# SSD mixer: the token-tile-0 to token-tile-1 part of the decay product is factored at token 127 into two per-head vectors and one matmul per group

A Trainium2 kernel in raw Bass, reviewed for correctness before it was run.

## The reference

~~~python
import math
import jax
import jax.numpy as jnp
from jax import lax
import numpy as np
D_MODEL = 1024
BATCH = 1
SEQ = 256
DEPTH = 1
N_ATTN_HEADS = 8
HEAD_DIM = 64
D_ATTN = N_ATTN_HEADS * HEAD_DIM
ROT_DIM = HEAD_DIM // 4
ROPE_THETA = 500000.0
MOBA_BLOCK = 256
MOBA_TOPK = 3
MOBA_Q_CHUNK = 32
N_SSM_HEADS = 16
SSM_HEAD_DIM = 64
D_SSM = N_SSM_HEADS * SSM_HEAD_DIM
SSM_GROUPS = 2
SSM_HEADS_PER_GROUP = N_SSM_HEADS // SSM_GROUPS
D_STATE = 128
CONV_K = 4
SSD_CHUNK = 256
D_CONV = D_SSM + 2 * SSM_GROUPS * D_STATE
DT_MIN = 0.001
DT_MAX = 0.1
D_MIX = D_ATTN + D_SSM
D_IN_PROJ = 3 * D_ATTN + D_SSM + D_CONV + N_SSM_HEADS
SPLIT_POINTS = (D_ATTN, 2 * D_ATTN, 3 * D_ATTN, 3 * D_ATTN + D_SSM, 3 * D_ATTN + D_SSM + D_CONV)
D_FF = 2816
FFN_RESIDUAL_WEIGHT = 0.5
EPS = 1e-6
kernel_name = "hymba_moba_ssd_macaron_layer"
def rms_norm(x, w):
    xf = x.astype(jnp.float32)
    y = xf * lax.rsqrt(jnp.mean(xf * xf, axis=-1, keepdims=True) + EPS)
    return (y * w.astype(jnp.float32)).astype(x.dtype)
def swiglu(h, w1, w3, w2):
    return (jax.nn.silu(h @ w1) * (h @ w3)) @ w2
def pad_seq(t, axis, multiple):
    pad = (-t.shape[axis]) % multiple
    widths = [(0, 0)] * t.ndim
    widths[axis] = (0, pad)
    return jnp.pad(t, widths)
def rotary_tables(seq_len):
    inv_freq = ROPE_THETA ** (-jnp.arange(0, ROT_DIM, 2, dtype=jnp.float32) / ROT_DIM)
    ang = jnp.arange(seq_len, dtype=jnp.float32)[:, None] * inv_freq[None, :]
    return jnp.cos(ang), jnp.sin(ang)
def partial_rotary(t, cos, sin):
    half = ROT_DIM // 2
    tf = t[..., :ROT_DIM].astype(jnp.float32)
    r1, r2 = tf[..., :half], tf[..., half:]
    rot = jnp.concatenate([r1 * cos - r2 * sin, r2 * cos + r1 * sin], axis=-1)
    return jnp.concatenate([rot.astype(t.dtype), t[..., ROT_DIM:]], axis=-1)
def moba_attention(q, k, v):
    Bn, Hn, S, Dh = q.shape
    q, k, v = (pad_seq(t, 2, MOBA_BLOCK) for t in (q, k, v))
    S_pad = q.shape[2]
    nb = S_pad // MOBA_BLOCK
    topk = min(MOBA_TOPK, nb)
    kb = k.reshape(Bn, Hn, nb, MOBA_BLOCK, Dh)
    vb = v.reshape(Bn, Hn, nb, MOBA_BLOCK, Dh)
    k_mean = jnp.mean(kb.astype(jnp.float32), axis=3)
    n_chunks = S_pad // MOBA_Q_CHUNK
    q_chunks = jnp.moveaxis(q.reshape(Bn, Hn, n_chunks, MOBA_Q_CHUNK, Dh), 2, 0)
    b_idx = jnp.arange(Bn)[:, None, None, None]
    h_idx = jnp.arange(Hn)[None, :, None, None]
    scale = Dh ** -0.5
    L = MOBA_BLOCK
    def one_chunk(args):
        q_c, c = args
        q_pos = c * MOBA_Q_CHUNK + jnp.arange(MOBA_Q_CHUNK)
        own = (c * MOBA_Q_CHUNK) // MOBA_BLOCK
        gate = jnp.einsum('bhqd,bhnd->bhqn', q_c.astype(jnp.float32), k_mean)
        fully_past = jnp.arange(nb) < own
        gate = jnp.where(fully_past, gate, -jnp.inf)
        top_val, top_idx = lax.top_k(gate, topk)
        valid = jnp.isfinite(top_val)
        k_sel = kb[b_idx, h_idx, top_idx]
        v_sel = vb[b_idx, h_idx, top_idx]
        s_sel = jnp.einsum('bhqd,bhqjld->bhqjl', q_c, k_sel).astype(jnp.float32) * scale
        s_sel = jnp.where(valid[..., None], s_sel, -jnp.inf).reshape(Bn, Hn, MOBA_Q_CHUNK, topk * L)
        k_own = lax.dynamic_index_in_dim(kb, own, axis=2, keepdims=False)
        v_own = lax.dynamic_index_in_dim(vb, own, axis=2, keepdims=False)
        s_own = jnp.einsum('bhqd,bhld->bhql', q_c, k_own).astype(jnp.float32) * scale
        k_pos = own * MOBA_BLOCK + jnp.arange(MOBA_BLOCK)
        s_own = jnp.where(k_pos[None, :] <= q_pos[:, None], s_own, -jnp.inf)
        p = jax.nn.softmax(jnp.concatenate([s_sel, s_own], axis=-1), axis=-1).astype(v.dtype)
        p_sel = p[..., :topk * L].reshape(Bn, Hn, MOBA_Q_CHUNK, topk, L)
        p_own = p[..., topk * L:]
        return (jnp.einsum('bhqjl,bhqjld->bhqd', p_sel, v_sel)
                + jnp.einsum('bhql,bhld->bhqd', p_own, v_own))
    out = lax.map(one_chunk, (q_chunks, jnp.arange(n_chunks)))
    out = jnp.moveaxis(out, 0, 2).reshape(Bn, Hn, S_pad, Dh)
    return out[:, :, :S]
def causal_depthwise_conv(u, w, b):
    C = u.shape[-1]
    y = lax.conv_general_dilated(u, w[:, None, :].astype(u.dtype), window_strides=(1,),
                                 padding=[(CONV_K - 1, 0)],
                                 dimension_numbers=('NWC', 'WIO', 'NWC'),
                                 feature_group_count=C)
    return y + b
def segsum(a):
    T = a.shape[-1]
    cs = jnp.cumsum(a, axis=-1)
    diff = cs[..., :, None] - cs[..., None, :]
    mask = jnp.tril(jnp.ones((T, T), dtype=bool))
    return jnp.where(mask, diff, -jnp.inf)
def ssd_mixer(z, xBC, dt_raw, conv_w, conv_b, dt_bias, A_log, D_skip, norm_w):
    Bn, S, _ = xBC.shape
    G, R, P, N, Lc = SSM_GROUPS, SSM_HEADS_PER_GROUP, SSM_HEAD_DIM, D_STATE, SSD_CHUNK
    xBC = jax.nn.silu(causal_depthwise_conv(xBC, conv_w, conv_b))
    xs, Bm, Cm = jnp.split(xBC, (D_SSM, D_SSM + G * N), axis=-1)
    dt = jax.nn.softplus(dt_raw.astype(jnp.float32) + dt_bias.astype(jnp.float32))
    A = -jnp.exp(A_log.astype(jnp.float32)).reshape(G, R)
    xs, Bm, Cm, dt = (pad_seq(t, 1, Lc) for t in (xs, Bm, Cm, dt))
    S_pad = xs.shape[1]
    nc = S_pad // Lc
    X = xs.reshape(Bn, nc, Lc, G, R, P)
    Bc = Bm.reshape(Bn, nc, Lc, G, N)
    Cc = Cm.reshape(Bn, nc, Lc, G, N)
    dtc = dt.reshape(Bn, nc, Lc, G, R)
    a = jnp.transpose(dtc * A, (0, 3, 4, 1, 2))
    a_cs = jnp.cumsum(a, axis=-1)
    Xdt = X * dtc[..., None]
    decay_in = jnp.exp(segsum(a))
    CB = jnp.einsum('bclgn,bcsgn->bgcls', Cc, Bc)
    y_diag = jnp.einsum('bgrcls,bcsgrp->bclgrp', CB[:, :, None] * decay_in, Xdt)
    decay_states = jnp.exp(a_cs[..., -1:] - a_cs)
    states = jnp.einsum('bclgn,bgrcl,bclgrp->bcgrpn', Bc, decay_states, Xdt)
    states = jnp.concatenate([jnp.zeros_like(states[:, :1]), states], axis=1)
    a_last = jnp.pad(a_cs[..., -1], ((0, 0), (0, 0), (0, 0), (1, 0)))
    decay_chunk = jnp.exp(segsum(a_last))
    states = jnp.einsum('bgrzc,bcgrpn->bzgrpn', decay_chunk, states)[:, :-1]
    y_off = jnp.einsum('bclgn,bcgrpn,bgrcl->bclgrp', Cc, states, jnp.exp(a_cs))
    y = y_diag + y_off + X * D_skip.astype(jnp.float32).reshape(G, R)[:, :, None]
    y = y.reshape(Bn, S_pad, D_SSM)[:, :S]
    y = y * jax.nn.silu(z.astype(jnp.float32))
    y = rms_norm(y.reshape(Bn, S, G, D_SSM // G), norm_w.reshape(G, D_SSM // G))
    return y.reshape(Bn, S, D_SSM).astype(z.dtype)
def setup_inputs(seed: int = 0) -> dict:
    key = jax.random.key(seed)
    ks = jax.random.split(key, 20)
    f32 = jnp.float32
    def normal(k, shape, scale):
        return jax.random.normal(k, shape, f32) * scale
    def gain(k, shape):
        return 1.0 + 0.02 * jax.random.normal(k, shape, f32)
    dt_init = jnp.exp(jax.random.uniform(ks[9], (DEPTH, N_SSM_HEADS), f32,
                                         math.log(DT_MIN), math.log(DT_MAX)))
    return {
        "x": normal(ks[0], (BATCH, SEQ, D_MODEL), 1.0),
        "ffn1_norm": gain(ks[1], (DEPTH, D_MODEL)),
        "ffn1_w1": normal(ks[2], (DEPTH, D_MODEL, D_FF), D_MODEL ** -0.5),
        "ffn1_w3": normal(ks[3], (DEPTH, D_MODEL, D_FF), D_MODEL ** -0.5),
        "ffn1_w2": normal(ks[4], (DEPTH, D_FF, D_MODEL), D_FF ** -0.5),
        "mix_norm": gain(ks[5], (DEPTH, D_MODEL)),
        "w_in": normal(ks[6], (DEPTH, D_MODEL, D_IN_PROJ), D_MODEL ** -0.5),
        "conv_w": normal(ks[7], (DEPTH, CONV_K, D_CONV), CONV_K ** -0.5),
        "conv_b": normal(ks[8], (DEPTH, D_CONV), 0.01),
        "dt_bias": dt_init + jnp.log(-jnp.expm1(-dt_init)),
        "A_log": jnp.log(jax.random.uniform(ks[10], (DEPTH, N_SSM_HEADS), f32, 1.0, 16.0)),
        "D_skip": 1.0 + 0.1 * jax.random.normal(ks[11], (DEPTH, N_SSM_HEADS), f32),
        "attn_out_norm": gain(ks[12], (DEPTH, D_ATTN)),
        "ssd_out_norm": gain(ks[13], (DEPTH, D_SSM)),
        "w_out": normal(ks[14], (DEPTH, D_MIX, D_MODEL), D_MIX ** -0.5),
        "ffn2_norm": gain(ks[15], (DEPTH, D_MODEL)),
        "ffn2_w1": normal(ks[16], (DEPTH, D_MODEL, D_FF), D_MODEL ** -0.5),
        "ffn2_w3": normal(ks[17], (DEPTH, D_MODEL, D_FF), D_MODEL ** -0.5),
        "ffn2_w2": normal(ks[18], (DEPTH, D_FF, D_MODEL), D_FF ** -0.5),
        "final_norm": gain(ks[19], (D_MODEL,)),
    }
def reference(x, ffn1_norm, ffn1_w1, ffn1_w3, ffn1_w2, mix_norm, w_in, conv_w, conv_b,
              dt_bias, A_log, D_skip, attn_out_norm, ssd_out_norm, w_out,
              ffn2_norm, ffn2_w1, ffn2_w3, ffn2_w2, final_norm):
    Bn, S, _ = x.shape
    cos, sin = rotary_tables(S)
    def heads(t):
        return t.reshape(Bn, S, N_ATTN_HEADS, HEAD_DIM).transpose(0, 2, 1, 3)
    for l in range(DEPTH):
        h = rms_norm(x, ffn1_norm[l])
        x = x + FFN_RESIDUAL_WEIGHT * swiglu(h, ffn1_w1[l], ffn1_w3[l], ffn1_w2[l])
        h = rms_norm(x, mix_norm[l])
        proj = h @ w_in[l]
        q, k, v, z, xBC, dt_raw = jnp.split(proj, SPLIT_POINTS, axis=-1)
        attn = moba_attention(partial_rotary(heads(q), cos, sin),
                              partial_rotary(heads(k), cos, sin), heads(v))
        attn = rms_norm(attn.transpose(0, 2, 1, 3).reshape(Bn, S, D_ATTN), attn_out_norm[l])
        ssd = ssd_mixer(z, xBC, dt_raw, conv_w[l], conv_b[l], dt_bias[l], A_log[l],
                        D_skip[l], ssd_out_norm[l])
        x = x + jnp.concatenate([attn, ssd], axis=-1) @ w_out[l]
        h = rms_norm(x, ffn2_norm[l])
        x = x + FFN_RESIDUAL_WEIGHT * swiglu(h, ffn2_w1[l], ffn2_w3[l], ffn2_w2[l])
    return rms_norm(x, final_norm)
_drawn_inputs = setup_inputs
def setup_inputs(seed=0):
    import zlib
    import numpy as np
    out = dict(_drawn_inputs(seed))
    spreads = {}
    factors = {'ffn1_norm': 4.797,
     'conv_b': 7.336,
     'attn_out_norm': 6.924,
     'ssd_out_norm': 4.88,
     'ffn2_norm': 8.0,
     'final_norm': 2.846}
    for name, (base, spread) in spreads.items():
        noise = np.random.default_rng([zlib.crc32(name.encode()), seed]).standard_normal(out[name].shape)
        drawn = base * np.exp(spread * noise) if base else spread * noise
        out[name] = jnp.asarray(drawn.astype(out[name].dtype))
    for name, factor in factors.items():
        out[name] = (out[name] * factor).astype(out[name].dtype)
    return out
~~~

## The kernel before

This version passed the check below.

Parts that the change does not touch are left out, as marked.

~~~python
from contextlib import ExitStack
import numpy as np
import concourse.bass as bass
from concourse import mybir
P = 128
SEQ, D, F = 256, 1024, 2816
TT = SEQ // P
KD = D // P
HEADS, HD, ROT = 8, 64, 16
D_ATTN = HEADS * HD
SH, SP_, GROUPS = 16, 64, 2
D_SSM = SH * SP_
N_STATE, TAPS = 128, 4
D_CONV = D_SSM + 2 * GROUPS * N_STATE
D_IN = 3 * D_ATTN + D_SSM + D_CONV + SH
D_MIX = D_ATTN + D_SSM
CT = D_CONV // P
EPS = 1e-6
THETA = 500000.0
MASKED = -(2.0 ** 99)
RAW_SLOTS, HALF_SLOTS = 3, 6
HALF = 1024
FT = F // P
FI = FT // 2
WIDE_FROM = 2
DOWN_ORDER = (1, 2, 4, 6, 5, 7, 3)
DOWN_PARTS = (4, 5, 5, 7)
PAIRS = FI - 1
LAST_PAIR = FI - 1
MIX_UNIT0 = 3 * FI
CONV_ORDER = (8, 9, 10, 11, 0, 1, 2, 3, 4, 5, 6, 7)
CHUNKS = ("z0", "q", "k", "z1", "v")
M_CHUNK = {"z0": 0, "q": 16, "k": 20, "z1": 24, "v": 28}
M_CONV, M_OUT = 4, 32
CHUNK_COL = {"q": 0, "k": D_ATTN, "v": 2 * D_ATTN, "z0": 3 * D_ATTN, "z1": 3 * D_ATTN + 512}
OUT_ROWS = (4, 5, 6, 7, 8, 9, 10, 11, 0, 1, 2, 3)
MIX_HALVES = 12 + 4 * len(CHUNKS) + 12
MIX_UNITS = MIX_HALVES // 2
MIX_HALF0 = 4 * FI
MIX_SLOT = (4, 3, 2, 5, 0, 1)
FFN_SLOT = ((0, 1, 3, 5), (0, 1, 2, 5))
SPLIT_LEFT, SPLIT_REST = 4, (2, 3)
# ... lines 43 to 46 left out
P_BANK = {1: 4, 2: 0, 3: 1, 4: 2, 5: 5, 6: 6, 7: 7}
GU_BANK = 3
C_ID, C_TRI, C_COS, C_SIN, C_SEL, C_AHEAD, C_END = 0, 128, 384, 416, 448, 464, 720
LEAST = -3.0e38
DT_ROWS = 3 * SH
# ... lines 52 to 67 left out
def build(nc, x_in, w1s, w3s, w2s, norms, w_in, conv_w, conv_b, dt_bias, A_log, D_skip,
          attn_norm, ssd_norm, w_out, consts, out):
    f32, f32r = mybir.dt.float32, mybir.dt.float32r
    ALU, ACT, AX = mybir.AluOpType, mybir.ActivationFunctionType, mybir.AxisListType
    with ExitStack() as ctx:
        def sb(name, shape, dtype=f32):
            return ctx.enter_context(nc.sbuf_tensor(name, shape, dtype))
        def sem(name):
            return ctx.enter_context(nc.semaphore(name))
# ... lines 77 to 86 left out
        ROW = 96
# ... lines 88 to 98 left out
        cs_heads = nc.dram_tensor("cs_heads", (SH, SEQ), f32, kind="Internal").ap()
# ... lines 100 to 104 left out
        with ExitStack() as ahead_of_kv:
            odd_hi = ahead_of_kv.enter_context(nc.sbuf_tensor("odd_hi", [P, 2, HALF], f32r))
# ... lines 107 to 110 left out
        with ExitStack() as mixer:
            xbc, qT, kT = (mixer.enter_context(nc.sbuf_tensor(name, shape, f32)) for name, shape in (
# ... lines 113 to 115 left out
        with ExitStack() as ahead_of_sums:
            odd_lo = ahead_of_sums.enter_context(nc.sbuf_tensor("odd_lo", [P, 2, HALF], f32r))
# ... lines 118 to 145 left out
        bank = ctx.enter_context(nc.psum_tensor("bank", [P, 8, 512], f32))
        G_BANK, U_BANK = 4, 5
        PAIR_T_BANK = 6
        T_BANKS = (6, 7)
# ... lines 150 to 241 left out
        cs_tok_ready = sem("cs_tok_ready")
        csT_done = sem("csT_done")
        csT_ready = sem("csT_ready")
        cs_stored = sem("cs_stored")
        cs_loaded = [sem(f"cs_loaded{j}") for j in range(4)]
        tap_ready = sem("tap_ready")
        taps_done = sem("taps_done")
        xbc_ready = sem("xbc_ready")
        cb_done = sem("cb_done")
        cb_ready = sem("cb_ready")
        cb_masked = sem("cb_masked")
        xT_done = sem("xT_done")
        x_tok_ready = sem("x_tok_ready")
        skip_ready = sem("skip_ready")
        proj_out = sem("proj_out")
        decay_arg = sem("decay_arg")
        decay_ready = sem("decay_ready")
        m_ready = sem("m_ready")
        y_done = sem("y_done")
        y_added = sem("y_added")
        gated = sem("gated")
        rotated = sem("rotated")
        qkT_done = sem("qkT_done")
        qkT_ready = sem("qkT_ready")
        scores_done = sem("scores_done")
        max_ready = sem("max_ready")
        probs_ready = sem("probs_ready")
        probsT_done = sem("probsT_done")
        probsT_ready = sem("probsT_ready")
        pv_done = sem("pv_done")
        out_stored = sem("out_stored")
        block = ctx.enter_context(nc.Block())
        def cs_row(h):
            if h < 8:
                return norm_w[:, h // 4, (h % 4) * SEQ:(h % 4 + 1) * SEQ]
            t, c = h % 4 // 2, h % 2 * SEQ
            return normed[:, t, c:c + SEQ] if h < 12 else z_silu[:, t, 512 + c:512 + c + SEQ]
        def cols_half(t, half):
            return t.rearrange("p (k f) -> p k f", k=KD)[:, :, half * P:(half + 1) * P]
        def by_tile(t):
            return t.rearrange("p (k f) -> p k f", k=KD)
        def ffn_half(n, i, odd, kind):
            r = raw[:, (FFN_UNIT0[n] + kind) % RAW_SLOTS, :]
            return 4 * i + (FFN_HALF0[n] + 2 * odd + kind), FFN_SLOT[n][first_even(n, i, odd) + kind], cols_half(r, odd)
        def first_even(n, i, odd):
            return 2 if (n, odd) == (1, 0) and isinstance(i, int) and i == 0 else 2 * odd
        def odd_src(kind):
            return ffn_half(1, 0, 1, kind)[2]
        def w2_raw(n, odd):
            return raw_odd if odd else raw[:, (FFN_UNIT0[n] + 2) % RAW_SLOTS, :]
        def w2_blocks(n, odd):
            return w2_raw(n, odd).rearrange("p (b c) -> p b c", b=4)
        def w2_wait(eng, n, i, odd):
            if odd:
                eng.wait_ge(raw_odd_loaded, i * 8 + (8 + 8 * PAIRS * n))
            else:
# ... lines 298 to 309 left out
        def ffn_load(eng, n, i, kind):
            s = (FFN_UNIT0[n] + kind) % RAW_SLOTS
            dst = raw[:, s, :]
            src = (w1s, w3s)[kind][n].rearrange("(k p) f -> p k f", p=P)[:, :, bass.ts(i, 2 * P)]
            eng.dma_start(dst.rearrange("p (k f) -> p k f", k=KD), src).then_inc(raw_loaded[s], 16)
        def mix_load(eng, u):
            s = (MIX_UNIT0 + u) % RAW_SLOTS
# ... lines 317 to 325 left out
            else:
                r = OUT_ROWS[2 * (u - M_OUT // 2)]
                src = w_out.rearrange("(t p) d -> p t d", p=P)[:, r:r + 2, :]
                dst = dst.rearrange("p (t d) -> p t d", t=2)
            eng.dma_start(dst, src).then_inc(raw_loaded[s], 16)
        @block.sync
        def _(sp):
# ... lines 333 to 350 left out
            def gate_up_loads(n, i):
                for kind in range(2):
                    if n or not isinstance(i, int) or i > 1:
                        sp.wait_ge(half_ready, 4 * i + (FFN_HALF0[n] - 4 + 2 + kind + 1))
                    ffn_load(sp, n, i, kind)
            def w2_load(n, i, odd, wait=True):
                if wait:
                    sp.wait_ge(corner_ready, i + (PAIRS * n - 1))
# ... lines 359 to 397 left out
            for t, c in ((0, 1), (0, 0), (1, 0)):
# ... lines 399 to 402 left out
                cols = slice(c * 512, (c + 1) * 512)
                sp.dma_start(out[t * P:(t + 1) * P, cols], normed[:, t, cols]).then_inc(out_stored, 16)
            sp.wait_ge(out_stored, 16 * 2 * TT)
        @block.gpsimd
        def _(pool):
            steps = [0]
            def step(ins):
                steps[0] += 1
                ins.then_inc(pool_step, 1)
                pool.wait_ge(pool_step, steps[0])
            pool.memset(cs_rows[:, :, :], 0.0).then_inc(zeros_ready, 1)
# ... lines 414 to 545 left out
        def _(act):
# ... lines 547 to 676 left out
            def copy_halves(n, i, odd, kind):
# ... lines 678 to 683 left out
                act.activation(halves[:, kind, :, :].rearrange("p j l -> p (j l)"), bank[:, GU_BANK, :],
                               ACT.Copy).then_inc(halves_copied, 1)
            def silu_sum(n, i, odd):
                act.wait_ge(halves_added, wide_tile(n, i, odd) + 1)
                act.activation(silu_g, silu_g, ACT.Silu).then_inc(silu_ready, 1)
            def product_hi(n, i, odd, cols=SEQ):
                if odd == 0:
                    act.wait_ge(first_products, PAIRS * n + i)
                act.wait_ge(gu_ready, looped(n, i, odd) + 1)
                act.activation(gu_hi[:, odd, 0:cols], gu[:, odd, 0:cols], ACT.Copy).then_inc(gu_hi_ready, 1)
            def ffn_step(n, i, parity):
                copy_halves(n, i, 0, 0)
# ... lines 696 to 722 left out
            def pair_silu(n, t):
                act.wait_ge(pair_done, 2 * n + t + 1)
                g = bank[:, t, :].rearrange("p (j c) -> p j c", j=2)[:, :, 0:P]
                dst = z_silu[:, t, 0:2 * P].rearrange("p (j c) -> p j c", j=2)
                act.activation(dst, g, ACT.Silu).then_inc(pair_silu_ready, 1)
            def first_pair(n):
                left_hi(n, 0, 0)
# ... lines 730 to 750 left out
                act.activation(gu_hi[:, :, :], both, ACT.Copy)
                act.activation(gu, both, ACT.Copy).then_inc(pair_copied, 1)
                ffn_hi(n, 1, 1, 1)
            def second_pair(n):
# ... lines 755 to 789 left out
            act.wait_ge(params_loaded, 16 * 6)
            act.activation(wdt_parts[:, :, 0:SH], wdt[:, :, :], ACT.Copy).then_inc(wdt_hi_ready, 1)
            act.activation(wdt_parts[:, :, SH:2 * SH], wdt[:, :, :], ACT.Copy).then_inc(wdt_hi_ready, 1)
            mix_hi(2)
            mix_hi(3)
# ... lines 795 to 804 left out
            act.activation(conv_p[:, :, :], bank[:, G_BANK, 0:(TAPS + 1) * CT].rearrange("p (k c) -> p k c", c=CT),
                           ACT.Copy).then_inc(conv_p_ready, 1)
            def chunk_out(c, t, func, dst):
                if c == "z0" and t == 0:
                    act.wait_ge(z0_first, 1)
                else:
                    act.wait_ge(half_used, M_CHUNK[c] + 4)
                act.activation(dst[:, t, :], bank[:, chunk_bank(c) + t, :], func).then_inc(proj_out, 1)
            def first_tap(j):
                act.wait_ge(half_used, M_CONV + j + 1)
                if j == 0:
                    act.wait_ge(conv_p_ready, 1)
                if j >= 4:
                    act.wait_ge(xbc_ready, j - 3)
                c = CONV_ORDER[j]
                act.activation(conv_acc[:, j % 4, :], bank[:, conv_bank(j), 0:SEQ], ACT.Identity,
                               bias=conv_p[:, TAPS, c:c + 1], scale=conv_p[:, TAPS - 1, c:c + 1]).then_inc(tap_ready, 1)
            def conv_silu(j):
                act.wait_ge(taps_done, j + 1)
                act.activation(xbc[:, CONV_ORDER[j], :], conv_acc[:, j % 4, :], ACT.Silu).then_inc(xbc_ready, 1)
            def x_tok_out(j):
                for t in range(TT):
                    act.wait_ge(xT_done, TT * j + t + 1)
                    act.activation(x_tok[:, t, j * 512:(j + 1) * 512], bank[:, 6 + t, :], ACT.Copy).then_inc(x_tok_ready, 1)
            def decay_exp(h0):
                if h0 % 4 == 0:
                    act.wait_ge(cs_loaded[h0 // 4], 16)
                for h in (h0, h0 + 1):
                    if h >= 2:
                        act.wait_ge(m_ready, 2 * (h - 1))
                    for s, (a, b) in enumerate(((0, 256), (256, 384))):
                        act.activation(decay[:, h % 2, a:b], cs_row(h)[:, s * P:], ACT.Relu,
                                       bias=dts[:, 7, s, h:h + 1], scale=-1.0).then_inc(decay_arg, 1)
                for h in (h0, h0 + 1):
                    act.wait_ge(decay_arg, 2 * (h + 1))
                    act.activation(decay[:, h % 2, :], decay[:, h % 2, :], ACT.Exp, scale=-1.0).then_inc(decay_ready, 1)
            def square_mix(col, first_col, count):
                for t in range(TT):
                    act.wait_ge(gated, count + t + 1)
                    act.activation(conv_acc[:, 2 * t:2 * t + 2, :],
                                   normed[:, t, first_col:first_col + 512].rearrange("p (a b) -> p a b", a=2), ACT.Square,
                                   accum_out=sumsq[:, 0, col + t:col + t + 1]).then_inc(sq_ready, 1)
            def qkT_out(dst, bank0, count):
                for t in range(TT):
                    act.wait_ge(qkT_done, count + t + 1)
                    act.activation(dst[:, :, t * P:(t + 1) * P], bank[:, bank0 + t, :].rearrange("p (k c) -> p k c", k=4),
                                   ACT.Copy).then_inc(qkT_ready, 1)
            def softmax_exp(h):
                act.wait_ge(max_ready, h + 1)
                for t, (a, b) in enumerate(((0, 128), (128, 384))):
                    act.activation(probs[h % 4][:, a:b], probs[h % 4][:, a:b], ACT.Exp,
                                   bias=row_bias[:, h, t:t + 1], scale=HD ** -0.5,
                                   accum_out=row_sum[:, t, h:h + 1]).then_inc(probs_ready, 1)
            def probsT_out(h):
                act.wait_ge(probsT_done, h + 1)
                act.activation(probsT[:, h, :], bank[:, probs_bank(h), 0:384], ACT.Copy).then_inc(probsT_ready, 1)
            for t in range(TT):
                chunk_out("z0", t, ACT.Silu, z_silu[:, :, 0:512])
# ... lines 863 to 867 left out
            for m in range(5, MIX_HALVES):
# ... lines 869 to 888 left out
                    softmax_exp(3)
                if m == 6:
                    act.wait_ge(dt_arg, 1)
                    act.activation(dts[:, 2, :, :], dts[:, 1, :, :], ACT.Exp).then_inc(dt_exp, 1)
                    act.activation(dts[:, 3, 0, :], alog16, ACT.Exp).then_inc(neg_a_ready, 1)
                if 7 <= m < 19:
                    conv_silu(m - 7)
                if m == 13:
                    for g in range(GROUPS):
                        act.wait_ge(cb_done, g + 1)
                        act.activation(cb[:, g, :], bank[:, 4 + g, 0:384], ACT.Copy).then_inc(cb_ready, 1)
                if m == 17:
                    x_tok_out(0)
                if m == 19:
                    act.activation(no_use[:, :], minus_half[:, :], ACT.Exp)
                    x_tok_out(1)
                if 20 <= m < 28:
                    decay_exp(2 * (m - 20))
                if m == 20:
                    for t in range(TT):
                        chunk_out("q", t, ACT.Copy, q_tok)
                if m == 24:
                    for t in range(TT):
                        chunk_out("k", t, ACT.Copy, k_tok)
                if m == 23:
                    qkT_out(qT, 2, 0)
                if m == 26:
                    square_mix(4, D_ATTN, 0)
                if m == 27:
                    qkT_out(kT, 0, TT)
                if m == 28:
                    for t in range(TT):
                        hT_hi_part(8 + t + 1, 4 + t, 8, t)
                    for t in range(TT):
                        chunk_out("z1", t, ACT.Silu, z_silu[:, :, 512:1024])
                if m == 30:
                    square_mix(6, D_ATTN + 512, 2)
# ... lines 926 to 937 left out
            for kind in range(2):
                act.wait_ge(pv_done, HEADS)
                act.activation(by_tile(odd_hi[:, kind, :]), odd_src(kind), ACT.Copy).then_inc(hi_ready, 1)
            square_x(2, 0, 0)
            square_x(2, 0, 1)
# ... lines 943 to 957 left out
            act.wait_ge(last_out, 1)
            act.dma_start(out[P:2 * P, 512:1024], normed[:, 1, 512:1024]).then_inc(out_stored, 16)
        @block.vector
        def _(dve):
            steps = [0]
            def step(ins):
                steps[0] += 1
                ins.then_inc(dve_step, 1)
                dve.wait_ge(dve_step, steps[0])
            def split_lo(half, columns):
# ... lines 968 to 970 left out
                if columns:
                    hi, lo = by_tile(hi), by_tile(lo)
                dve.tensor_tensor(lo, src, hi, ALU.subtract).then_inc(half_ready, 1)
            def ffn_lo(n, i, odd, kind):
                split_lo(ffn_half(n, i, odd, kind), True)
            def odd_split_lo(kind):
                dve.wait_ge(hi_ready, ffn_half(1, 0, 1, kind)[0] + 1)
                dve.tensor_tensor(by_tile(odd_lo[:, kind, :]), odd_src(kind), by_tile(odd_hi[:, kind, :].bitcast(f32)),
                                  ALU.subtract).then_inc(half_ready, 1)
            def mix_lo(m):
                split_lo(mix_half(m), by_columns(m))
            def update_x(n, t, c):
# ... lines 983 to 991 left out
                dve.scalar_tensor_tensor(xs, bank[:, 2 * t + c, :], 1.0 if n == 2 else 0.5, xs,
                                         ALU.mult, ALU.add).then_inc(x_ready, 1)
            def update_last():
                dve.wait_ge(fold_sum, 8)
                for j in range(2):
                    dve.wait_ge(acc_ready, 12 + j)
                    cols = slice(512 + j * SEQ, 512 + (j + 1) * SEQ)
                    xs = x[:, 1, cols]
                    dve.scalar_tensor_tensor(xs, bank[:, P_BANK[1] if j else 3, 0:SEQ], 0.5, xs, ALU.mult, ALU.add).then_inc(x_ready, 1)
            def scale_both(n, t):
                norm_half(n, t, 0).then_inc(scaled_left, 1)
                norm_half(n, t, 1).then_inc(scaled_right, 1)
            def first_weigh(t):
                dve.wait_ge(norm_spread, 1)
                left = slice(0, 512)
                dve.tensor_tensor(normed[:, t, left], x[:, t, left], bank[:, 2, :], ALU.mult).then_inc(first_weighed, 1)
            def rows_lo(odd, kind, low):
                slot, order = ffn_half(0, 0, odd, kind)[1], 2 * odd + kind + 1
# ... lines 1010 to 1012 left out
            def weigh_x(n, t, c):
# ... lines 1014 to 1016 left out
                cols = slice(c * 512, (c + 1) * 512)
                dve.tensor_tensor(normed[:, t, cols], x[:, t, cols], norm_w[:, n % 2, cols], ALU.mult).then_inc(weighed, 1)
            def scale_left(n, t):
                dve.wait_ge(weighed, weighed_count(n, t) - 1)
# ... lines 1021 to 1030 left out
            def hT_lo_part(count, bank_n, row, t):
                dve.wait_ge(hT_hi_ready, count)
                part = slice(t * P, (t + 1) * P)
                dve.tensor_tensor(hT_lo[:, row:row + 4, part],
                                  bank[:, bank_n, :].rearrange("p (k c) -> p k c", k=4),
                                  hT_hi[:, row:row + 4, part].bitcast(f32), ALU.subtract).then_inc(hT_ready, 1)
            def norm_lo(n, t):
                for j in range(2):
# ... lines 1039 to 1042 left out
            def left_sums(n, i, odd):
                p, w = PAIRS * n + i, w2_blocks(n, odd)
                w2_wait(dve, n, i, odd)
                if not (isinstance(p, int) and p == 0):
                    dve.wait_ge(sums_ready, p)
                dve.tensor_tensor(w2_sum[:, T1:T3 + 1, :], w[:, 1:4:2, :], w[:, 0:2, :], ALU.subtract).then_inc(sum_done, 1)
            def middle_sum(n, i, odd):
                p, w = PAIRS * n + i, w2_blocks(n, odd)
                dve.wait_ge(sum_done, p * 3 + 1)
                dve.tensor_tensor(w2_sum[:, T2, :], w[:, 3, :], w2_sum[:, T1, :], ALU.subtract).then_inc(sum_done, 1)
            def pair_sum4(n, i, odd):
                p = PAIRS * n + i
# ... lines 1055 to 1057 left out
                dve.tensor_tensor(w2_sum[:, T4, :], w2_blocks(n, odd)[:, 2, :], w2_sum[:, T2, :],
                                  ALU.subtract).then_inc(sum_done, 1)
            def operand_sums(n, i):
                p = PAIRS * n + i
# ... lines 1062 to 1192 left out
            def first_pair(n):
# ... lines 1194 to 1213 left out
                dve.wait_ge(pair_copied, n + 1)
                dve.tensor_tensor(gu_lo[:, :, :], gu, gu_hi[:, :, :].bitcast(f32), ALU.subtract).then_inc(gu_split, 2)
                ffn_lo(n, 1, 1, 1)
                operand_sums(n, 0)
# ... lines 1218 to 1241 left out
            def first_square():
                right = slice(512, 1024)
                dve.wait_ge(x_loaded[1], 16)
                dve.tensor_tensor_reduce(x_tok[:, 0, right], x[:, 0, right], x[:, 0, right], 1.0 / D, EPS,
                                         ALU.mult, ALU.add, sumsq[:, 1, 0:1]).then_inc(sq_ready, 1)
            def first_right(t):
                right = slice(512, 1024)
# ... lines 1249 to 1288 left out
            dve.tensor_tensor(wdt_parts[:, :, 2 * SH:], wdt[:, :, :], wdt_parts[:, :, 0:SH].bitcast(f32),
                              ALU.subtract).then_inc(wdt_ready, 1)
            mix_lo(4)
            mix_lo(5)
            v = dts[:, 0, :, :]
            def softplus_argument():
                dve.wait_ge(dt_done, 1)
                step(dve.tensor_copy(v, bank[:, 6, 0:TT * SH].rearrange("p (t h) -> p t h", t=TT)))
                dve.scalar_tensor_tensor(dts[:, 1, :, :], v, -1.0, v, ALU.mult, ALU.min).then_inc(dt_arg, 1)
            def atanh_argument():
                e, w, p = (dts[:, j, :, :] for j in (2, 4, 5))
# ... lines 1300 to 1303 left out
            def cumsum_out():
                dve.wait_ge(cs_done, 1)
                cs = bank[:, 6, 0:TT * SH].rearrange("p (t h) -> p t h", t=TT)
                dve.tensor_copy(cs_rows[:, :, 0:SH], cs).then_inc(cs_tok_ready, 1)
                dve.tensor_copy(dts[:, 7, :, :], cs).then_inc(cs_tok_ready, 1)
            def cumsum_T_out():
                dve.wait_ge(csT_done, 1)
                dve.tensor_copy(csT[:, :], bank[0:SH, 7, 0:SEQ]).then_inc(csT_ready, 1)
            def conv_taps(j0):
                dve.wait_ge(tap_ready, j0 + 2)
                done = {}
                for s in (1, 2, 3):
                    for j in (j0, j0 + 1):
                        acc, u, c = conv_acc[:, j % 4, :], bank[:, conv_bank(j), :], CONV_ORDER[j]
                        if s > 1:
                            dve.wait_ge(dve_step, done[j])
                        ins = dve.scalar_tensor_tensor(acc[:, s:SEQ], u[:, 0:SEQ - s],
                                                       conv_p[:, TAPS - 1 - s, c:c + 1], acc[:, s:SEQ],
                                                       ALU.mult, ALU.add)
                        if s < 3:
                            steps[0] += 1
                            ins.then_inc(dve_step, 1)
                            done[j] = steps[0]
                        else:
                            ins.then_inc(taps_done, 1)
            def weigh(h):
                g = h // 8
                if h == 0:
                    dve.wait_ge(cb_masked, 2)
                if h >= 2:
                    dve.wait_ge(y_done, h - 1)
                dve.wait_ge(decay_ready, h + 1)
                for s, (a, b) in enumerate(((0, 256), (256, 384))):
                    dve.scalar_tensor_tensor(mix_m[:, h % 2, a:b], cb[:, g, a:b], dts[:, 6, s, h:h + 1],
                                             decay[:, h % 2, a:b], ALU.mult, ALU.mult).then_inc(m_ready, 1)
            def ssd_add(g):
                cols = slice(D_ATTN + 512 * g, D_ATTN + 512 * (g + 1))
                dve.wait_ge(y_done, 8 * (g + 1))
                dve.wait_ge(skip_ready, 4)
                for t in range(TT):
                    dve.tensor_tensor(normed[:, t, cols], bank[:, 6 + t, :], normed[:, t, cols], ALU.add).then_inc(y_added, 1)
            def ssd_gate(g):
                cols = slice(D_ATTN + 512 * g, D_ATTN + 512 * (g + 1))
                for t in range(TT):
                    dve.wait_ge(y_added, 2 * g + t + 1)
                    dve.wait_ge(proj_out, 8 if g else 2)
                    dve.tensor_tensor(normed[:, t, cols], normed[:, t, cols], z_silu[:, t, 512 * g:512 * (g + 1)],
                                      ALU.mult).then_inc(gated, 1)
            def mix_scale(col, cols, count):
                dve.wait_ge(mix_w_loaded, 32)
                for t in range(TT):
                    dve.wait_ge(rstd_ready, count + t + 1)
                    dve.scalar_tensor_tensor(normed[:, t, cols], normed[:, t, cols], rstd[:, col + t:col + t + 1],
                                             mix_w[:, cols], ALU.mult, ALU.mult).then_inc(scaled, 1)
            def score_max(h):
                dve.wait_ge(scores_done, h + 1)
                if h >= 4:
                    dve.wait_ge(probsT_done, h - 3)
                s, kept = bank[:, score_bank(h), :], probs[h % 4]
# ... lines 1363 to 1379 left out
            for m in range(5, MIX_HALVES):
# ... lines 1381 to 1388 left out
                if m == 29:
                    for h in range(4):
                        score_max(h)
                for split in splits(m):
                    mix_lo(split)
                if m in (30, 31):
                    score_max(2 * (m - 28))
                    score_max(2 * (m - 28) + 1)
                if m < 18 and m % 2 == 0:
                    conv_taps(m - 6)
                if m == 7:
                    atanh_argument()
                if m == 13:
                    cumsum_out()
                    cumsum_T_out()
                if 20 <= m < 28 and m != 24:
                    weigh(2 * (m - 20))
                    weigh(2 * (m - 20) + 1)
                if m == 25:
                    ssd_gate(0)
                if m == 27:
                    mix_scale(4, slice(D_ATTN, D_ATTN + 512), 4)
                if m == 29:
                    ssd_gate(1)
                if m == 32:
                    mix_scale(6, slice(D_ATTN + 512, D_MIX), 6)
                if m == 35:
                    for t in range(TT):
                        hT_lo_part(10 + t + 1, 4 + t, 0, t)
                    attention_out()
                if m == 37:
                    mix_scale(8, slice(0, D_ATTN), 8)
                if m == 39:
                    for t in range(TT):
                        hT_lo_part(12 + t + 1, 4 + t, 4, t)
                if m == 40:
                    for kind in range(2):
# ... lines 1426 to 1452 left out
        def _(pe):
            def three(dst, lhs, rhs, start, stop):
                pe.matmul(dst, lhs[0], rhs[0], start=start, stop=False, skip_group_check=True)
                pe.matmul(dst, lhs[0], rhs[1], start=False, stop=False, skip_group_check=True)
# ... lines 1457 to 1461 left out
            def tok(t):
                return slice(t * P, (t + 1) * P)
            def columns_product(slot, dst, part=slice(0, SEQ), tiles=range(KD)):
                for k in tiles:
                    last = three(dst[:, part], w_cols(slot, k), hT(k, part), k == 0, k == KD - 1)
# ... lines 1467 to 1479 left out
            def down_first(n, i):
# ... lines 1481 to 1485 left out
                product(n, 2, start, False)
                product(n, 4, start, False).then_inc(first_products, 1)
            def down_second(n, i):
                p, start, stop = PAIRS * n + i + 1, isinstance(i, int) and i == 0, isinstance(i, int) and i == PAIRS - 1
# ... lines 1490 to 1492 left out
                for j in (6, 5, 7):
                    last = product(n, j, start, stop)
                    if stop:
                        last.then_inc(last_products, 1)
                product(n, 3, start, False).then_inc(second_products, 1)
            def down_last(n):
                pe.wait_ge(last_ready, 2 * n + 2)
# ... lines 1500 to 1596 left out
            def ffn(n):
# ... lines 1598 to 1605 left out
                else:
                    pe.wait_ge(half_ready, h0 + 2)
                    pair_product(n, 0, 0)
                    pe.wait_ge(half_ready, h0 + 4)
                    pair_product(n, 0, 1, range(KD // 2))
                    norm_transposes(2 * n, 1)
# ... lines 1612 to 1636 left out
            def spread_norm():
# ... lines 1638 to 1640 left out
                for c in range(2):
                    pe.matmul(bank[:, 2 + c, :], ones_rows, norm_rows[:, c * 512:(c + 1) * 512],
                              start=True, stop=True).then_inc(norm_spread, 1)
            warm_up()
            spread_norm()
# ... lines 1646 to 1671 left out
            def cumsum():
# ... lines 1673 to 1675 left out
                pe.matmul(bank[:, 6, SH:2 * SH], tri[:, P:SEQ], a[:, 0, :], start=True, stop=False)
                pe.matmul(bank[:, 6, SH:2 * SH], tri[:, 0:P], a[:, 1, :], start=False, stop=True).then_inc(cs_done, 1)
            def cumsum_T():
                pe.wait_ge(cs_tok_ready, 2)
# ... lines 1680 to 1682 left out
            def cb_products():
                pe.wait_ge(xbc_ready, 4)
                for g in range(GROUPS):
                    b, c = xbc[:, 8 + g, :], xbc[:, 10 + g, :]
                    pe.matmul(bank[:, 4 + g, 0:SEQ], b[:, 0:P], c, start=True, stop=True)
                    pe.matmul(bank[:, 4 + g, SEQ:SEQ + P], b[:, P:SEQ], c[:, P:SEQ], start=True, stop=True).then_inc(cb_done, 1)
            def x_transposes(j):
                pe.wait_ge(xbc_ready, 4 + 4 * (j + 1))
                if j == 1:
                    pe.wait_ge(x_tok_ready, 2)
                else:
                    pe.wait_ge(csT_ready, 1)
# ... lines 1695 to 1727 left out
                if m == M_CHUNK["k"]:
                    pe.wait_ge(taps_done, 12)
                if m == M_CHUNK["z1"]:
                    pe.wait_ge(qkT_ready, 2)
                if m == M_CHUNK["v"]:
                    pe.wait_ge(qkT_ready, 4)
                chunk_part(m, 0)
                if m in (30, 31):
                    scores(2 * (m - 28))
                chunk_part(m, 1).then_inc(half_used, 1)
            def ssd_out(h):
                pe.wait_ge(m_ready, 2 * (h + 1))
                if h == 0:
                    pe.wait_ge(x_tok_ready, 4)
                if h == 8:
                    pe.wait_ge(y_added, 2)
                m, c, o = mix_m[:, h % 2, :], slice(h * SP_, (h + 1) * SP_), slice((h % 8) * SP_, (h % 8 + 1) * SP_)
                pe.matmul(bank[:, 6, o], m[:, 0:P], x_tok[:, 0, c], start=True, stop=True)
                pe.matmul(bank[:, 7, o], m[:, P:SEQ], x_tok[:, 0, c], start=True, stop=False)
                pe.matmul(bank[:, 7, o], m[:, SEQ:SEQ + P], x_tok[:, 1, c], start=False, stop=True).then_inc(y_done, 1)
            def mix_transposes(count, col, free, free_count):
                pe.wait_ge(free, free_count)
                for t in range(TT):
                    pe.wait_ge(scaled, count + t + 1)
                    transpose_rows(t, col, 4 + t)
            def qk_transposes(tensor, bank0, count):
                pe.wait_ge(rotated, count)
                for t in range(TT):
                    for k in range(4):
                        last = pe.transpose(bank[:, bank0 + t, k * P:(k + 1) * P], tensor[:, t, k * P:(k + 1) * P], ident)
                    last.then_inc(qkT_done, 1)
            def scores(h0):
                if h0 == 0:
                    pe.wait_ge(qkT_ready, 4)
                    pe.wait_ge(hT_ready, 10)
                elif h0 == 2:
                    pe.wait_ge(proj_out, 8)
                else:
                    pe.wait_ge(probsT_ready, h0 - 2)
                p, heads = h0 // 2, [(h, slice(HD * (h % 2), HD * (h % 2 + 1))) for h in (h0, h0 + 1)]
                for h, r in heads:
                    pe.matmul(bank[:, score_bank(h), 0:P], qT[r, p, 0:P], kT[r, p, 0:P], start=True, stop=True)
                for h, r in heads:
                    pe.matmul(bank[:, score_bank(h), P:P + SEQ], qT[r, p, P:SEQ], kT[r, p, :],
                              start=True, stop=True).then_inc(scores_done, 1)
            def probs_transposes(h):
                pe.wait_ge(probs_ready, 2 * (h + 1))
# ... lines 1775 to 1780 left out
            def pv(h):
# ... lines 1782 to 1787 left out
                pe.matmul(bank[:, 7, c], pt[:, P:SEQ], v_tok[:, 0, c], start=True, stop=False)
                pe.matmul(bank[:, 7, c], pt[:, SEQ:SEQ + P], v_tok[:, 1, c], start=False, stop=True).then_inc(pv_done, 1)
            def out_part(j, t, c):
                slot = mix_half(M_OUT + j)[1]
# ... lines 1792 to 1826 left out
            for m in range(M_CONV, M_OUT + 8):
                if m < M_CONV + CT:
                    conv_half(m - M_CONV)
                elif m < M_OUT:
                    chunk_half(m)
                else:
                    out_half(m - M_OUT)
                if m == 4:
                    dt_transposes()
                if m == 12:
                    cumsum()
                    cb_products()
                if m == 13:
                    cumsum_T()
                if m == 16:
                    x_transposes(0)
                if m == 18:
                    x_transposes(1)
                if 20 <= m < 28:
                    ssd_out(2 * (m - 20))
                    ssd_out(2 * (m - 20) + 1)
                if m == 22:
                    qk_transposes(q_tok, 2, 2)
                if m == 26:
                    qk_transposes(k_tok, 0, 4)
                if m == 27:
                    mix_transposes(0, D_ATTN, cb_ready, 2)
                if 29 <= m < 32:
                    probs_transposes(2 * (m - 29))
                    probs_transposes(2 * (m - 29) + 1)
                if m == 28:
                    scores(0)
                    scores(2)
                if m == 32:
                    probs_transposes(6)
                    probs_transposes(7)
                    for h in range(4):
                        pv(h)
                if m == 33:
                    pv(4)
                    pv(5)
                if m == 34:
                    pv(6)
                    pv(7)
                    mix_transposes(2, D_ATTN + 512, probsT_ready, HEADS)
# ... lines 1872 to 1907 left out
_INS = ["x", "ffn1_norm", "ffn1_w1", "ffn1_w3", "ffn1_w2", "mix_norm", "w_in", "conv_w", "conv_b",
        "dt_bias", "A_log", "D_skip", "attn_out_norm", "ssd_out_norm", "w_out",
        "ffn2_norm", "ffn2_w1", "ffn2_w3", "ffn2_w2", "final_norm"]
def kernel(**inputs):
# ... lines 1912 to 1915 left out
    for name in _INS + ["shape_constants"]:
# ... lines 1917 to 1923 left out
        t[name] = nc.dram_tensor(f"in_{name}", a.shape, mybir.dt.from_np(a.dtype), kind="ExternalInput").ap()
    out = nc.dram_tensor("out_x", (SEQ, D), mybir.dt.float32, kind="ExternalOutput").ap()
# ... lines 1926 to 1932 left out
~~~

## The change

The mixer stops building the 128x128 decay block that links source tokens 0-127 to target tokens 128-255 for each head. It writes that decay as exp(cs[l]-cs[127]) * exp(cs[127]-cs[s]). The source factor and dt scale the token-major x, one 512-column matmul per group applies the head-shared `cb` block, and the target factor is applied as the result is added to `normed`. Relu, Exp, weighting and matmul work per head shrinks to the two diagonal blocks, and the dead `xbc` tiles and PSUM banks 4 and 5 hold the intermediates.

~~~diff
--- before.py
+++ after.py
@@ -256,8 +256,14 @@
         proj_out = sem("proj_out")
         decay_arg = sem("decay_arg")
         decay_ready = sem("decay_ready")
         m_ready = sem("m_ready")
+        cross_arg = sem("cross_arg")
+        cross_exp = sem("cross_exp")
+        cross_weight_ready = sem("cross_weight_ready")
+        cross_x_ready = sem("cross_x_ready")
+        cross_done = sem("cross_done")
+        cross_added = sem("cross_added")
         y_done = sem("y_done")
         y_added = sem("y_added")
         gated = sem("gated")
         rotated = sem("rotated")
@@ -275,8 +281,14 @@
             if h < 8:
                 return norm_w[:, h // 4, (h % 4) * SEQ:(h % 4 + 1) * SEQ]
             t, c = h % 4 // 2, h % 2 * SEQ
             return normed[:, t, c:c + SEQ] if h < 12 else z_silu[:, t, 512 + c:512 + c + SEQ]
+        def cs_turns():
+            for h0, place in ((0, norm_w[:, :, :]), (8, normed[:, :, 0:512]), (12, z_silu[:, :, 512:1024])):
+                rows = place.rearrange("p t (h l) -> p t h l", l=SEQ)
+                yield slice(h0, h0 + (4 if h0 else 8)), rows[:, :, :, P - 1]
+        def cross_x(g):
+            return xbc[:, 2 * g:2 * g + 2, :].rearrange("p c l -> p (c l)")
         def cols_half(t, half):
             return t.rearrange("p (k f) -> p k f", k=KD)[:, :, half * P:(half + 1) * P]
         def by_tile(t):
             return t.rearrange("p (k f) -> p k f", k=KD)
@@ -831,14 +843,27 @@
                     act.wait_ge(cs_loaded[h0 // 4], 16)
                 for h in (h0, h0 + 1):
                     if h >= 2:
                         act.wait_ge(m_ready, 2 * (h - 1))
-                    for s, (a, b) in enumerate(((0, 256), (256, 384))):
-                        act.activation(decay[:, h % 2, a:b], cs_row(h)[:, s * P:], ACT.Relu,
+                    for s in range(TT):
+                        own = slice(s * P, (s + 1) * P)
+                        act.activation(decay[:, h % 2, own], cs_row(h)[:, own], ACT.Relu,
                                        bias=dts[:, 7, s, h:h + 1], scale=-1.0).then_inc(decay_arg, 1)
                 for h in (h0, h0 + 1):
                     act.wait_ge(decay_arg, 2 * (h + 1))
-                    act.activation(decay[:, h % 2, :], decay[:, h % 2, :], ACT.Exp, scale=-1.0).then_inc(decay_ready, 1)
+                    both = decay[:, h % 2, 0:SEQ]
+                    act.activation(both, both, ACT.Exp, scale=-1.0).then_inc(decay_ready, 1)
+            def cross_decays():
+                act.wait_ge(cross_arg, 6)
+                act.activation(dts[:, 0, :, :], dts[:, 0, :, :], ACT.Exp).then_inc(cross_exp, 1)
+            def cross_weigh(g):
+                act.wait_ge(cross_weight_ready, 1)
+                act.wait_ge(x_tok_ready, 4)
+                for h in range(8 * g, 8 * g + 8):
+                    o = slice((h - 8 * g) * SP_, (h - 8 * g + 1) * SP_)
+                    ins = act.activation(cross_x(g)[:, o], x_tok[:, 0, h * SP_:(h + 1) * SP_], ACT.Copy,
+                                         scale=dts[:, 1, 0, h:h + 1])
+                ins.then_inc(cross_x_ready, 1)
             def square_mix(col, first_col, count):
                 for t in range(TT):
                     act.wait_ge(gated, count + t + 1)
                     act.activation(conv_acc[:, 2 * t:2 * t + 2, :],
@@ -903,8 +928,12 @@
                     act.activation(no_use[:, :], minus_half[:, :], ACT.Exp)
                     x_tok_out(1)
                 if 20 <= m < 28:
                     decay_exp(2 * (m - 20))
+                if m == 20:
+                    cross_decays()
+                if m in (21, 23):
+                    cross_weigh((m - 21) // 2)
                 if m == 20:
                     for t in range(TT):
                         chunk_out("q", t, ACT.Copy, q_tok)
                 if m == 24:
@@ -1332,16 +1361,38 @@
                     dve.wait_ge(cb_masked, 2)
                 if h >= 2:
                     dve.wait_ge(y_done, h - 1)
                 dve.wait_ge(decay_ready, h + 1)
-                for s, (a, b) in enumerate(((0, 256), (256, 384))):
-                    dve.scalar_tensor_tensor(mix_m[:, h % 2, a:b], cb[:, g, a:b], dts[:, 6, s, h:h + 1],
-                                             decay[:, h % 2, a:b], ALU.mult, ALU.mult).then_inc(m_ready, 1)
+                for s in range(TT):
+                    own = slice(s * P, (s + 1) * P)
+                    dve.scalar_tensor_tensor(mix_m[:, h % 2, own], cb[:, g, 2 * s * P:(2 * s + 1) * P], dts[:, 6, s, h:h + 1],
+                                             decay[:, h % 2, own], ALU.mult, ALU.mult).then_inc(m_ready, 1)
+            def cross_arguments():
+                for j in range(4):
+                    dve.wait_ge(cs_loaded[j], 16)
+                for heads, turn in cs_turns():
+                    before, after = (dts[:, 7, s, heads].rearrange("p (t h) -> p t h", t=TT) for s in range(TT))
+                    dst = [dts[:, 0, s, heads].rearrange("p (t h) -> p t h", t=TT) for s in range(TT)]
+                    dve.tensor_tensor(dst[0], turn, before, ALU.subtract).then_inc(cross_arg, 1)
+                    dve.tensor_tensor(dst[1], after, turn, ALU.subtract).then_inc(cross_arg, 1)
+            def cross_weight():
+                dve.wait_ge(cross_exp, 1)
+                dve.tensor_tensor(dts[:, 1, 0, :], dts[:, 0, 0, :], dts[:, 6, 0, :], ALU.mult).then_inc(cross_weight_ready, 1)
+            def cross_add(g):
+                dve.wait_ge(cross_done, g + 1)
+                dve.wait_ge(skip_ready, 4)
+                for h in range(8):
+                    o = slice(h * SP_, (h + 1) * SP_)
+                    y = normed[:, 1, D_ATTN + 512 * g:D_ATTN + 512 * (g + 1)][:, o]
+                    dve.scalar_tensor_tensor(y, bank[:, 4 + g, o], dts[:, 0, 1, 8 * g + h:8 * g + h + 1], y,
+                                             ALU.mult, ALU.add).then_inc(cross_added, 1)
             def ssd_add(g):
                 cols = slice(D_ATTN + 512 * g, D_ATTN + 512 * (g + 1))
                 dve.wait_ge(y_done, 8 * (g + 1))
                 dve.wait_ge(skip_ready, 4)
                 for t in range(TT):
+                    if t:
+                        dve.wait_ge(cross_added, 8 * g + 8)
                     dve.tensor_tensor(normed[:, t, cols], bank[:, 6 + t, :], normed[:, t, cols], ALU.add).then_inc(y_added, 1)
             def ssd_gate(g):
                 cols = slice(D_ATTN + 512 * g, D_ATTN + 512 * (g + 1))
                 for t in range(TT):
@@ -1403,8 +1454,14 @@
                     cumsum_T_out()
                 if 20 <= m < 28 and m != 24:
                     weigh(2 * (m - 20))
                     weigh(2 * (m - 20) + 1)
+                if m == 19:
+                    cross_arguments()
+                if m == 20:
+                    cross_weight()
+                if m in (23, 26):
+                    cross_add((m - 23) // 3)
                 if m == 25:
                     ssd_gate(0)
                 if m == 27:
                     mix_scale(4, slice(D_ATTN, D_ATTN + 512), 4)
@@ -1742,10 +1799,12 @@
                 if h == 8:
                     pe.wait_ge(y_added, 2)
                 m, c, o = mix_m[:, h % 2, :], slice(h * SP_, (h + 1) * SP_), slice((h % 8) * SP_, (h % 8 + 1) * SP_)
                 pe.matmul(bank[:, 6, o], m[:, 0:P], x_tok[:, 0, c], start=True, stop=True)
-                pe.matmul(bank[:, 7, o], m[:, P:SEQ], x_tok[:, 0, c], start=True, stop=False)
-                pe.matmul(bank[:, 7, o], m[:, SEQ:SEQ + P], x_tok[:, 1, c], start=False, stop=True).then_inc(y_done, 1)
+                pe.matmul(bank[:, 7, o], m[:, P:SEQ], x_tok[:, 1, c], start=True, stop=True).then_inc(y_done, 1)
+            def ssd_cross(g):
+                pe.wait_ge(cross_x_ready, g + 1)
+                pe.matmul(bank[:, 4 + g, :], cb[:, g, P:SEQ], cross_x(g), start=True, stop=True).then_inc(cross_done, 1)
             def mix_transposes(count, col, free, free_count):
                 pe.wait_ge(free, free_count)
                 for t in range(TT):
                     pe.wait_ge(scaled, count + t + 1)
@@ -1844,14 +1903,16 @@
                     x_transposes(1)
                 if 20 <= m < 28:
                     ssd_out(2 * (m - 20))
                     ssd_out(2 * (m - 20) + 1)
+                if m in (22, 25):
+                    ssd_cross((m - 22) // 3)
                 if m == 22:
                     qk_transposes(q_tok, 2, 2)
                 if m == 26:
                     qk_transposes(k_tok, 0, 4)
                 if m == 27:
-                    mix_transposes(0, D_ATTN, cb_ready, 2)
+                    mix_transposes(0, D_ATTN, cross_added, 16)
                 if 29 <= m < 32:
                     probs_transposes(2 * (m - 29))
                     probs_transposes(2 * (m - 29) + 1)
                 if m == 28:
~~~

## The check

The check is the build for the chip, then a run in the instruction-level simulator with its race detector on. The run must end, and the outputs must be finite and agree with the reference within bounds. The ways it can end:

A. it passes
B. a data race: two accesses to the same memory (SBUF, PSUM or DRAM) that nothing orders, a PSUM bank conflict among them
C. a semaphore race: a wait that different increments can meet, or an increment or clear that is not ordered with a wait and can change what the wait sees
D. deadlock or hang: instructions wait on each other for ever, whether the build finds the cycle, the simulator stops, or the run times out
E. NaN or inf turns up in an output or on the way
F. wrong values: finite, but they differ from the reference by more than the check allows
G. a read of memory that was never written or still holds another tile's data, or an access out of bounds
H. the build refuses the kernel: no space, an operand or instruction that the hardware rules do not allow, or a check of the builder such as low-precision accumulation
I. the chip stops the program with an error

## The review, before the run

**Algebra and layout.** `weigh` pairs mix_m[0:128] with cb[0:128] and mix_m[128:256] with cb[256:384]. `ssd_out` multiplies these by x_tok tiles 0 and 1, which is right for the diagonal blocks.
- `cs_turns` matches `cs_row` head by head. norm_w gives heads 0-7 as t*4+h, normed gives 8-11 and z_silu gives 12-15 as t*2+h, all at column 127.
- dst[0] is cs127-cs[s] and dst[1] is cs[l]-cs127. Both are at most zero apart from rounding, so Exp cannot overflow. A factor underflows only where the true product is negligible.
- dt enters once, through `dts[:, 6, 0, :]` in `cross_weight`.
- The causal mask should leave cb[:, g, 128:256] intact, because every l there exceeds every s.

**Semaphore counts.**
- `cross_arg`: 3 turns x 2 = 6, and ACT waits for 6.
- `cross_exp` and `cross_weight_ready`: 1 each.
- `cross_x_ready` and `cross_done`: 1 per group, waited at g+1.
- `cross_added`: 8 per group. `ssd_add` waits for 8*g+8 and `mix_transposes(0, …)` for 16.
- `decay_arg` and `m_ready` stay at two per head, `decay_ready` and `y_done` at one, so the old waits still hold.

**Deadlock walk.** DVE m=19 (arguments) → ACT m=20 (exp, after `decay_exp(0)`) → DVE m=20 (weight, after `weigh(1)`) → ACT m=21 → PE m=22 → DVE m=23.
- Group 1 goes ACT m=23 → PE m=25 → DVE m=26 → PE m=27.
- Each wait points to work placed earlier on the other engine.
- `ssd_out(8)` needs y_added 2. `ssd_add(0)` cannot precede `weigh(7)` at m=23, and its `cross_add(0)` is also at m=23.

**dts rows 0 and 1.** These held the softplus argument and -|v|. The cs_loaded waits follow the cumsum, which follows dt, so the visible readers are finished. The same chain passes through `cs_tok_ready`, so DVE's read of its own `dts[:, 7]` is ordered. That matters because the Trainium skill's VectorE page says back-to-back program order does not make a same-engine read-after-write safe.

**cs row storage.** DVE now also reads norm_w, normed[:, :, 0:512] and z_silu[:, :, 512:1024]. ACT waits for cross_arg 6 before `decay_exp(2)`. Any reload gated on Relus past heads 0-1, and ACT's own z1 write at m=28, therefore come after the reads.

**xbc tiles 0-3.** `cross_weigh` waits for `x_tok_ready` 4, so all x transposes have read xbc. Groups use disjoint tiles. Only the last of eight activations increments, which relies on ACT completing in order. The old code does the same with gu_hi and `pair_copied`. odd_hi is written only after pv_done, and odd_lo after hi_ready, both far later.

**Banks 4 and 5.** ACT's cb copy at m=13 precedes `cross_x_ready`. `cb_products` at m=12 waits only for xbc_ready 4, so the conv halves still in flight cannot be in banks 4 or 5. The waits on k, z1 and v put those chunks in 0/1 and 2/3. A q chunk there would be evacuated at ACT m=20, before the first cross matmul. The next writer, `mix_transposes(0, …)`, waits until both `cross_add` calls have read.

**PSUM flags.** `ssd_out` uses start on separate column slices of banks 6 and 7. The Trainium skill's PSUM page says this clears written-bits, not data, so earlier heads survive. The cross output is 512 fp32, exactly one bank.

**Masked cb on PE.** PE passed m_ready 2, which DVE raised only after cb_masked 2.

**Build rules.** The tensor_tensor patterns have two free dims. `ACT.Copy` with a per-partition scale is within the documented scale operand. Six more semaphores should fit, though the full count is not visible.

**Least trusted place.** `for j in range(4): dve.wait_ge(cs_loaded[j], 16)` at DVE m=19. ACT used to need the fourth load only at m=26. If the unseen issuer interleaved loads 2 and 3 with weight loads gated on later `half_ready` values, this would hang. Their destinations appear free early, so issue right after `cs_stored` is the likelier reading. Second is an unseen scratch user of xbc tiles 0-3, such as the rotary code.

Chances: A 0.79, B 0.06, C 0.01, D 0.05, E 0.01, F 0.04, G 0.01, H 0.03, I 0.00.

Forecast: A

## The result

The version passed the check. It also gave the right result on a Trainium2 chip.

## An earlier try

An earlier version of this change failed with a data race:

~~~text
PsumBankConflict: PSUM bank conflict (core 0): Activation READ(bank) and the earlier PE WRITE(bank) both use PSUM bank 2, partitions 0-31, and nothing orders them: the earlier instruction is PE instruction #1564 and engine Activation is only synchronized with PE instructions through #1543. Two engines may not access one 2048-byte PSUM bank within the same 32-partition quadrant at the same time, reads included and whether or not their bytes overlap (here partitions 0-127 on PE and 0-127 on Activation): the bank is one single-ported RAM per partition and the hardware does not arbitrate. On trn2 the NEFF runs to completion and NRT reports TRAINIUM_NC_ERROR_TYPE_PSUM_COLLISION (NRT_EXEC_COMPLETED_WITH_ERR, code 1004), a colliding read can return corrupted data and a colliding Activation or DVE write is mostly dropped; measured for every pairing of a PE write, an Activation read or write and a DVE read or write in one block, clean across quadrants and across banks. Order the two with a semaphore wait, or put them on different banks. (neuron-cc's scheduler fences such pairs, in a pass concourse does not run; Tile serializes the accesses to each PSUM bank.)
[cut]
~~~

From that version to this one:

~~~diff
--- before.py
+++ after.py
@@ -927,18 +927,19 @@
                 if m == 19:
                     act.activation(no_use[:, :], minus_half[:, :], ACT.Exp)
                     x_tok_out(1)
                 if 20 <= m < 28:
                     decay_exp(2 * (m - 20))
                 if m == 20:
                     cross_decays()
                 if m in (21, 23):
                     cross_weigh((m - 21) // 2)
+                if m == 20:
                     for t in range(TT):
                         chunk_out("q", t, ACT.Copy, q_tok)
                 if m == 24:
                     for t in range(TT):
                         chunk_out("k", t, ACT.Copy, k_tok)
                 if m == 23:
                     qkT_out(qT, 2, 0)
                 if m == 26:
                     square_mix(4, D_ATTN, 0)
~~~

## Which parts matter

Each of these was run through the same check:

- the change without its part at lines 840 to 907 (from `act.activation(decay[:, h % 2, :], decay[:, h % 2, :], ACT.Exp, scale=`) of the kernel before: read memory that it had not written, or went out of bounds ("RuntimeError: Attempt to read data for sbuf tensor decay (id: 23) accessed memory that's partially uninitialized")

## Why

**Decay columns.** The two Relus of `decay_exp` now write columns 0:256 of a slot (`own = slice(s * P, (s + 1) * P)`, s = 0, 1). The Exp is cut to match: `both = decay[:, h % 2, 0:SEQ]`. `weigh` reads only 0:256 of a `decay` slot, and `ssd_out` reads only 0:256 of a `mix_m` slot. The run without the part at lines 840 to 907 bears on this place. That part also holds `cross_decays`, `cross_weigh` and their calls, but the error names `decay`. With the old Exp over `decay[:, h % 2, :]` kept, columns 256:384 have no writer before it, and the run stopped on a partially uninitialized read of `decay`.

**The q evacuation.** `chunk_out("q", …)` stands under its own `if m == 20:`. In the earlier try that line was missing, so the loop fell under `if m in (21, 23):` and ran twice. The second run, on ACT trip 23, waits only for `half_used` 20, which is long met. PE has `qk_transposes(q_tok, 2, 2)` on trip 22, and it writes banks 2 and 3. ACT's wait for those transposes (`qkT_done` in `qkT_out`) comes later in the same trip. The reported unordered pair is an ACT read and a PE write on bank 2, which fits. `chunk_bank` is left out, so the match with q's bank is an inference. By count the extra run would also raise `proj_out` by two, which would let the `proj_out` 8 waits pass early; no run reported that.

**Placement of the group-0 matmul.** PE's order is `ssd_cross(0)` on trip 22 and `ssd_out(8)` on trip 24. `ssd_out(8)` waits for `y_added` 2. The second of those increments comes from `ssd_add(0)` at t = 1, which waits for `cross_added` 8. `cross_add(0)` waits for `cross_done` 1, which `ssd_cross(0)` gives. Putting `ssd_cross(0)` after `ssd_out(8)` would close a cycle (not run).

**The factor chain.** The chain is DVE 19 (`cross_arg`, 3 turns x 2 = 6), ACT 20 (`cross_exp`), DVE 20 (`cross_weight_ready`), then ACT 21. On ACT, `decay_exp(0)` stands before `cross_decays()`, so the `decay_ready` 2 that `weigh(1)` needs on DVE trip 20 does not depend on `cross_exp`. `cross_arguments` adds waits on all four `cs_loaded` semaphores on DVE trip 19, and ACT keeps its own; that the run ended shows that the loads do arrive.

**Banks 4 and 5.** ACT copies `cb` out on trip 13, long before `cross_x_ready` can let PE write there again. PE's next write there in the printed code is `mix_transposes(0, D_ATTN, cross_added, 16)`, after all 2 x 8 reads by `cross_add`. The `scaled` wait in that function gives a second order, since `mix_scale(4, …)` follows `cross_add(1)` on DVE. Whether the old `cb_ready` 2 would have been enough was not run.

**normed, tile 1.** `cross_add` writes it and `ssd_add` reads it, both on DVE. `dve.wait_ge(cross_added, 8 * g + 8)` stands between them at t = 1. The Trainium skill's VectorE page says that program order on that engine does not make a read after a write safe. Dropping the wait was not run.

**xbc and values.** `cross_weigh` overwrites xbc tiles 0-3 only after `act.wait_ge(x_tok_ready, 4)`, when both groups of x transposes have been copied out. exp(cs127 - cs[s]) times exp(cs[l] - cs127) equals the old factor. Both exponents are at most zero apart from rounding, so nothing overflows. dt enters once, through `dts[:, 6, 0, :]`.

**Not settled.** The size of the numerical margin, and which of the new waits are strictly needed, were not run.

## On a chip

A simulator pass covers the orders that its detector models; on silicon a missed PSUM conflict can give wrong data and an error status, because the banks do not arbitrate, as the Trainium skill's PSUM page and the tool message both say. The page adds that near the edge of the overlap a read can be wrong without the error. This version also gave the right result on a Trainium2 chip, so no wrong data was seen in the run made there.

## The review in hindsight

The forecast was right. The deciding steps were the deadlock walk, which ordered DVE 19, ACT 20, DVE 20, ACT 21, PE 22 and DVE 23 with real counts, and the chain for banks 4 and 5.

Two real gaps remain. The review checked which columns `weigh` and `ssd_out` read, but never said that the Exp must shrink together with the Relus; the run that kept the old Exp, and that also lacked `cross_decays` and `cross_weigh`, stopped on an uninitialized read of `decay`.

It also wrote that a q chunk "would be evacuated at ACT m=20" without noting that the second `if m == 20:` is what makes this true. That guard is the only difference between this version and the earlier try.

The place it trusted least, the `cs_loaded` waits on DVE trip 19, held.

For `mix_transposes(0, …)` it credited only `cross_added`; the `scaled` wait, visible in the same function, orders the same pair.

## What to carry to other kernels

When new calls are put into a long trip schedule, check that every old statement still stands under its own guard. One lost `if` made a PSUM evacuation run twice, and the repeat had only a stale wait that was already met. When a producer's column range is narrowed, check every consumer of the dropped columns, in-place passes over the whole buffer included, since one left as it was may read columns that nothing writes any more.
